# Merging the per-block reciprocal-root activations on EM into whole-width ones in the RWKV pair loop, with new semaphore counts and slots

A Trainium2 kernel in raw Bass, reviewed for correctness before it was run.

## The reference

~~~python
import math
import jax
import jax.numpy as jnp
from jax import lax
import numpy as np
D_MODEL = 1024
BATCH = 1
SEQ = 1024
DEPTH = 1
DEC_BATCH = 8
DEC_SEQ = 1
PAST_LEN = 8192
PAGE_SIZE = 128
RWKV_HEAD_DIM = 64
RWKV_HEADS = D_MODEL // RWKV_HEAD_DIM
RWKV_WIDTH = RWKV_HEADS * RWKV_HEAD_DIM
LORA_DECAY = max(32, int(round(1.8 * D_MODEL ** 0.5 / 32)) * 32)
LORA_ICLR = max(32, int(round(1.8 * D_MODEL ** 0.5 / 32)) * 32)
LORA_VRES = max(32, int(round(1.3 * D_MODEL ** 0.5 / 32)) * 32)
RWKV_GN_EPS = 64e-5
GLA_HEADS = 4
GLA_KEY_WIDTH = D_MODEL // 2
GLA_VAL_WIDTH = D_MODEL
GLA_DK = GLA_KEY_WIDTH // GLA_HEADS
GLA_DV = GLA_VAL_WIDTH // GLA_HEADS
GLA_GATE_RANK = 16
GLA_GATE_NORMALIZER = 16.0
GLA_CHUNK = 64
GLA_NORM_EPS = 1e-5
FFN_HIDDEN = ((((8 * D_MODEL + 2) // 3) + 255) // 256) * 256
NORM_EPS = 1e-6
SHIFT_SIZES = (RWKV_WIDTH, RWKV_WIDTH, RWKV_WIDTH, LORA_DECAY, LORA_ICLR)
REST_SIZES = (GLA_KEY_WIDTH, GLA_KEY_WIDTH, GLA_VAL_WIDTH, GLA_GATE_RANK, D_MODEL, D_MODEL)
N_SHIFT = sum(SHIFT_SIZES)
N_IN = N_SHIFT + sum(REST_SIZES)
kernel_name = "rwkv7_gla_parallel_hybrid_step"
def rmsnorm(x, g, eps=NORM_EPS):
    xf = x.astype(jnp.float32)
    y = xf * lax.rsqrt(jnp.mean(xf * xf, axis=-1, keepdims=True) + eps)
    return (y * g.astype(jnp.float32)).astype(x.dtype)
def split_cols(y, sizes):
    out, start = [], 0
    for s in sizes:
        out.append(y[..., start:start + s])
        start += s
    return out
def token_shift(y, y_prev, mu):
    shifted = jnp.concatenate([y_prev[:, None, :].astype(y.dtype), y[:, :-1]], axis=1)
    return y + mu.astype(y.dtype) * (shifted - y)
def rwkv7_recurrence(r, decay, k, v, kk, a, s0):
    f32 = jnp.float32
    xs = tuple(jnp.swapaxes(t.astype(f32), 0, 1) for t in (r, decay, k, v, kk, a))
    def step(S, inp):
        r_t, w_t, k_t, v_t, kk_t, a_t = inp
        sa = jnp.einsum('bhvk,bhk->bhv', S, -kk_t)
        S = (S * w_t[:, :, None, :]
             + sa[..., None] * (kk_t * a_t)[:, :, None, :]
             + v_t[..., None] * k_t[:, :, None, :])
        o_t = jnp.einsum('bhvk,bhk->bhv', S, r_t)
        return S, o_t
    s_fin, o = lax.scan(step, s0.astype(f32), xs)
    return jnp.swapaxes(o, 0, 1), s_fin
def gla_chunked(q, k, v, log_a, s0):
    f32 = jnp.float32
    B, T, H, _ = q.shape
    DV = v.shape[-1]
    C = math.gcd(T, GLA_CHUNK)
    n = T // C
    def to_chunks(t):
        return t.astype(f32).reshape(B, n, C, H, t.shape[-1]).transpose(1, 0, 3, 2, 4)
    xs = tuple(to_chunks(t) for t in (q, k, v, log_a))
    causal = jnp.tril(jnp.ones((C, C), dtype=bool))
    def step(S, inp):
        qc, kc, vc, gc = inp
        b = jnp.cumsum(gc, axis=2)
        b_last = b[:, :, -1:, :]
        q_dec = qc * jnp.exp(b)
        k_dec = kc * jnp.exp(-b)
        att = jnp.where(causal, jnp.einsum('bhid,bhjd->bhij', q_dec, k_dec), 0.0)
        o = jnp.einsum('bhij,bhjv->bhiv', att, vc) + jnp.einsum('bhid,bhdv->bhiv', q_dec, S)
        S = (S * jnp.exp(b_last)[:, :, 0, :, None]
             + jnp.einsum('bhjd,bhjv->bhdv', kc * jnp.exp(b_last - b), vc))
        return S, o
    s_fin, o = lax.scan(step, s0.astype(f32), xs)
    o = o.transpose(1, 0, 3, 2, 4).reshape(B, T, H, DV)
    return o, s_fin
def hybrid_mixer(xn, prev, v_first, s_wkv0, s_gla0, lp):
    f32 = jnp.float32
    B, T, _ = xn.shape
    proj = xn @ lp['w_in']
    shifted = token_shift(proj[..., :N_SHIFT], prev @ lp['w_in'][:, :N_SHIFT], lp['mu'])
    r, k, v, w_lo, a_lo = split_cols(shifted, SHIFT_SIZES)
    gq, gk, gv, g_lo, gate_a, gate_b = split_cols(proj[..., N_SHIFT:], REST_SIZES)
    hs = (B, T, RWKV_HEADS, RWKV_HEAD_DIM)
    w_log = -jax.nn.softplus(-(lp['w0'] + jnp.tanh(w_lo) @ lp['w2']).astype(f32)) - 0.5
    decay = jnp.exp(-jnp.exp(w_log))
    if v_first is None:
        v_first = v
    else:
        v_lo = token_shift(xn @ lp['vres_w1'], prev @ lp['vres_w1'], lp['vres_mu'])
        v = v + (v_first - v) * jax.nn.sigmoid(lp['vres_v0'] + v_lo @ lp['vres_w2'])
    a = jax.nn.sigmoid((lp['a0'] + a_lo @ lp['a2']).astype(f32))
    kk = (k * lp['k_k']).astype(f32).reshape(hs)
    kk = kk / jnp.maximum(jnp.sqrt(jnp.sum(kk * kk, axis=-1, keepdims=True)), 1e-12)
    k = k.astype(f32) * (1.0 + (a - 1.0) * lp['k_a'].astype(f32))
    r_h = r.astype(f32).reshape(hs)
    k_h = k.reshape(hs)
    v_h = v.astype(f32).reshape(hs)
    o, s_wkv = rwkv7_recurrence(r_h, decay.reshape(hs), k_h, v_h, kk, a.reshape(hs), s_wkv0)
    mean = jnp.mean(o, axis=-1, keepdims=True)
    var = jnp.mean(jnp.square(o - mean), axis=-1, keepdims=True)
    o = ((o - mean) * lax.rsqrt(var + RWKV_GN_EPS) * lp['lnx_g'].astype(f32).reshape(RWKV_HEADS, RWKV_HEAD_DIM)
         + lp['lnx_b'].astype(f32).reshape(RWKV_HEADS, RWKV_HEAD_DIM))
    bonus = jnp.sum(r_h * k_h * lp['r_k'].astype(f32), axis=-1, keepdims=True) * v_h
    rwkv_out = (o + bonus).reshape(B, T, RWKV_WIDTH)
    ks = (B, T, GLA_HEADS, GLA_DK)
    log_a = jax.nn.log_sigmoid((g_lo @ lp['gla_a2'] + lp['gla_ab']).astype(f32)) / GLA_GATE_NORMALIZER
    o_g, s_gla = gla_chunked(gq.reshape(ks) * (GLA_DK ** -0.5), gk.reshape(ks),
                             gv.reshape(B, T, GLA_HEADS, GLA_DV), log_a.reshape(ks), s_gla0)
    o_g = o_g * lax.rsqrt(jnp.mean(o_g * o_g, axis=-1, keepdims=True) + GLA_NORM_EPS) * lp['gla_g'].astype(f32)
    gla_out = o_g.reshape(B, T, GLA_VAL_WIDTH)
    merged = jax.nn.sigmoid(gate_a.astype(f32)) * rwkv_out + jax.nn.sigmoid(gate_b.astype(f32)) * gla_out
    out = merged.astype(xn.dtype) @ lp['w_o']
    return out, xn[:, -1], s_wkv, s_gla, v_first
LAYER_KEYS = {
    'w_in': 'w_in', 'mu': 'mu_shift', 'w0': 'rwkv_w0', 'w2': 'rwkv_w2', 'a0': 'rwkv_a0', 'a2': 'rwkv_a2',
    'k_k': 'rwkv_k_k', 'k_a': 'rwkv_k_a', 'r_k': 'rwkv_r_k', 'lnx_g': 'rwkv_lnx_g', 'lnx_b': 'rwkv_lnx_b',
    'gla_a2': 'gla_a2', 'gla_ab': 'gla_ab', 'gla_g': 'gla_norm_g', 'w_o': 'w_o',
}
VRES_KEYS = {'vres_w1': 'vres_w1', 'vres_mu': 'vres_mu', 'vres_w2': 'vres_w2', 'vres_v0': 'vres_v0'}
def run_group(x, shift_state, wkv_state, gla_state, params):
    h = x
    new_shift, new_wkv, new_gla = [], [], []
    v_first = None
    for l in range(DEPTH):
        lp = {short: params[name][l] for short, name in LAYER_KEYS.items()}
        if l > 0:
            lp.update({short: params[name][l - 1] for short, name in VRES_KEYS.items()})
        xn = rmsnorm(h, params['norm_mix'][l])
        mix, sh, sw, sg, v_first = hybrid_mixer(xn, shift_state[l], v_first, wkv_state[l], gla_state[l], lp)
        h = h + mix.astype(h.dtype)
        xn = rmsnorm(h, params['norm_ffn'][l])
        gate, up = split_cols(xn @ params['ffn_w_gu'][l], (FFN_HIDDEN, FFN_HIDDEN))
        h = h + ((jax.nn.silu(gate) * up) @ params['ffn_w_down'][l]).astype(h.dtype)
        new_shift.append(sh)
        new_wkv.append(sw)
        new_gla.append(sg)
    y = rmsnorm(h, params['norm_final'])
    return y, jnp.stack(new_shift), jnp.stack(new_wkv), jnp.stack(new_gla)
def setup_inputs(seed: int = 0) -> dict:
    key = jax.random.key(seed)
    ks = iter(jax.random.split(key, 40))
    f32 = jnp.float32
    def nrm(shape, scale):
        return jax.random.normal(next(ks), shape, f32) * scale
    def unif(shape, lo, hi):
        return jax.random.uniform(next(ks), shape, f32, lo, hi)
    L, Lv, D = DEPTH, DEPTH - 1, D_MODEL
    return {
        'x_prompt': nrm((BATCH, SEQ, D), 1.0),
        'x_sample': nrm((DEC_BATCH, DEC_SEQ, D), 1.0),
        'state_shift': nrm((L, DEC_BATCH, D), 1.0),
        'state_wkv': nrm((L, DEC_BATCH, RWKV_HEADS, RWKV_HEAD_DIM, RWKV_HEAD_DIM), 0.05),
        'state_gla': nrm((L, DEC_BATCH, GLA_HEADS, GLA_DK, GLA_DV), 0.05),
        'norm_mix': 1.0 + nrm((L, D), 0.05),
        'w_in': nrm((L, D, N_IN), D ** -0.5),
        'mu_shift': unif((L, N_SHIFT), 0.0, 1.0),
        'rwkv_w0': unif((L, RWKV_WIDTH), -6.0, -1.0),
        'rwkv_w2': nrm((L, LORA_DECAY, RWKV_WIDTH), 0.5 * LORA_DECAY ** -0.5),
        'rwkv_a0': nrm((L, RWKV_WIDTH), 0.1),
        'rwkv_a2': nrm((L, LORA_ICLR, RWKV_WIDTH), 0.5 * LORA_ICLR ** -0.5),
        'rwkv_k_k': 0.85 + nrm((L, RWKV_WIDTH), 0.05),
        'rwkv_k_a': 1.0 + nrm((L, RWKV_WIDTH), 0.05),
        'rwkv_r_k': nrm((L, RWKV_HEADS, RWKV_HEAD_DIM), 0.1),
        'rwkv_lnx_g': 1.0 + nrm((L, RWKV_WIDTH), 0.05),
        'rwkv_lnx_b': nrm((L, RWKV_WIDTH), 0.01),
        'vres_w1': nrm((Lv, D, LORA_VRES), D ** -0.5),
        'vres_mu': unif((Lv, LORA_VRES), 0.0, 1.0),
        'vres_w2': nrm((Lv, LORA_VRES, RWKV_WIDTH), 0.5 * LORA_VRES ** -0.5),
        'vres_v0': nrm((Lv, RWKV_WIDTH), 0.1),
        'gla_a2': nrm((L, GLA_GATE_RANK, GLA_KEY_WIDTH), GLA_GATE_RANK ** -0.5),
        'gla_ab': nrm((L, GLA_KEY_WIDTH), 0.01),
        'gla_norm_g': 1.0 + nrm((L, GLA_DV), 0.05),
        'w_o': nrm((L, D, D), D ** -0.5),
        'norm_ffn': 1.0 + nrm((L, D), 0.05),
        'ffn_w_gu': nrm((L, D, 2 * FFN_HIDDEN), D ** -0.5),
        'ffn_w_down': nrm((L, FFN_HIDDEN, D), FFN_HIDDEN ** -0.5),
        'norm_final': 1.0 + nrm((D,), 0.05),
    }
def reference(x_prompt, x_sample, state_shift, state_wkv, state_gla, norm_mix, w_in, mu_shift,
              rwkv_w0, rwkv_w2, rwkv_a0, rwkv_a2, rwkv_k_k, rwkv_k_a, rwkv_r_k, rwkv_lnx_g, rwkv_lnx_b,
              vres_w1, vres_mu, vres_w2, vres_v0, gla_a2, gla_ab, gla_norm_g, w_o, norm_ffn,
              ffn_w_gu, ffn_w_down, norm_final):
    params = {
        'norm_mix': norm_mix, 'w_in': w_in, 'mu_shift': mu_shift,
        'rwkv_w0': rwkv_w0, 'rwkv_w2': rwkv_w2, 'rwkv_a0': rwkv_a0, 'rwkv_a2': rwkv_a2,
        'rwkv_k_k': rwkv_k_k, 'rwkv_k_a': rwkv_k_a, 'rwkv_r_k': rwkv_r_k,
        'rwkv_lnx_g': rwkv_lnx_g, 'rwkv_lnx_b': rwkv_lnx_b,
        'vres_w1': vres_w1, 'vres_mu': vres_mu, 'vres_w2': vres_w2, 'vres_v0': vres_v0,
        'gla_a2': gla_a2, 'gla_ab': gla_ab, 'gla_norm_g': gla_norm_g, 'w_o': w_o,
        'norm_ffn': norm_ffn, 'ffn_w_gu': ffn_w_gu, 'ffn_w_down': ffn_w_down, 'norm_final': norm_final,
    }
    B = x_prompt.shape[0]
    p_shift0 = jnp.zeros((DEPTH, B, D_MODEL), x_prompt.dtype)
    p_wkv0 = jnp.zeros((DEPTH, B, RWKV_HEADS, RWKV_HEAD_DIM, RWKV_HEAD_DIM), jnp.float32)
    p_gla0 = jnp.zeros((DEPTH, B, GLA_HEADS, GLA_DK, GLA_DV), jnp.float32)
    y_prompt, shift_p, wkv_p, gla_p = run_group(x_prompt, p_shift0, p_wkv0, p_gla0, params)
    y_sample, shift_s, wkv_s, gla_s = run_group(x_sample, state_shift, state_wkv, state_gla, params)
    return (y_prompt, y_sample, shift_p, wkv_p, gla_p, shift_s, wkv_s, gla_s)
_drawn_inputs = setup_inputs
def setup_inputs(seed=0):
    import zlib
    import numpy as np
    out = dict(_drawn_inputs(seed))
    spreads = {}
    factors = {'rwkv_lnx_b': 8.0, 'gla_ab': 8.0}
    for name, (base, spread) in spreads.items():
        noise = np.random.default_rng([zlib.crc32(name.encode()), seed]).standard_normal(out[name].shape)
        drawn = base * np.exp(spread * noise) if base else spread * noise
        out[name] = jnp.asarray(drawn.astype(out[name].dtype))
    for name, factor in factors.items():
        out[name] = (out[name] * factor).astype(out[name].dtype)
    return out
~~~

## The kernel before

This version passed the check below.

Parts that the change does not touch are left out, as marked.

~~~python
from contextlib import ExitStack
import concourse.bass as bass
from concourse import mybir
F32 = mybir.dt.float32
F32R = mybir.dt.float32r
I32 = mybir.dt.int32
ACT = mybir.ActivationFunctionType
ALU = mybir.AluOpType
AX_X = mybir.AxisListType.X
P = 128
D = 1024
KT = D // P
T = 1024
NS = 8
TS = T + NS
XC = T + 2 * NS
HD = 64
NP = D // P
CR = 64
NC = T // CR
GH = 4
DK = 128
DV = 256
VT = DV // P
CG = 128
NG = T // CG
F = 2816
FT = F // P
NORM_EPS = 1e-6
GN_EPS = 64e-5
GLA_EPS = 1e-5
GATE_NORM = 16.0
HALF_DECAY = 0.5 * float(2.718281828459045) ** -0.5
XB = [(0, 348), (348, 346), (694, 346)]
XT = [(0, 348), (348, 346), (694, 338)]
TB = [(0, 344), (344, 344), (688, 344)]
PB = [(0, 342), (342, 342), (684, 340)]
LEVELS = [2, 4, 8, 16, 32]
C_ONES, C_BONES, C_ID, C_IDS, C_NIDS = 0, 128, 256, 384, 448
C_MG, C_MK, C_ML, C_M2, C_M2T, C_OFF = 512, 640, 768, 832, 896, 960
C_MGB = C_OFF + 64 * len(LEVELS)
C_OFFB = C_MGB + 128
C_RR = C_OFFB + 128 * len(LEVELS)
C_RG = C_RR + T
C_CAUSAL = C_RG + T
C_DELTA = C_CAUSAL + 128
C_EPS = C_DELTA + NS
NCONST = C_EPS + 3
(P_MUR, P_MUK, P_MUV, P_W0, P_A0, P_KK, P_KA, P_RK, P_LNG, P_LNB) = range(10)
P_CMUR, P_CMUK, P_CMUV, P_HW0, P_HA0, P_CKA = range(10, 16)
NPAR = 16
W_R, W_K, W_V, W_G = 0, 1024, 2048, 3072
W_LORA = 4096
WP = 4224
G_Q, G_K, G_V, G_B = 0, 1024, 2048, 4096
WG = 6144
def hybrid_step(nc, xT, prevT, gains, consts, w_lo, w_glo, mu_lo, w_gla, w_gla2, glapar, w_pair, par,
                gla_s, wkv_s, w_o, w_gu, w_d, yT, shT, wkvp, glap, wkvs, glas):
    with ExitStack() as ctx:
        def rounded(name, off, n):
            with ExitStack() as below:
                if off:
                    below.enter_context(nc.sbuf_tensor(name + "_below", [P, off], F32))
                return below.enter_context(nc.sbuf_tensor(name, [P, n], F32R))
        A0 = 24832 + NCONST + 3 * KT
        A0 += -A0 % 8
        WOUT, WFFN = A0 + 8264, 24832 + C_BONES
        MGHR = [rounded(f"merged_high{kt}", kt * TS, TS) for kt in range(KT)]
        MGLR = [rounded(f"merged_low{kt}", 8320 + kt * TS, TS) for kt in range(KT)]
        WOHR = [rounded(f"wo_high{j}", WOUT + 1024 * j, D) for j in range(2)]
        WOLR = [rounded(f"wo_low{j}", WOUT + 2048 + 1024 * j, D) for j in range(2)]
        XHR = MGHR
        XLR = [rounded(f"x_low{kt}", 8256 + kt * TS, TS) for kt in range(KT)]
        WGHR = [rounded(f"gate_up_high{q}", WFFN + 2048 * q, D) for q in range(2)]
        WGLR = [rounded(f"gate_up_low{q}", WFFN + 2048 * q + 1024, D) for q in range(2)]
        arena = ctx.enter_context(nc.sbuf_tensor("arena", [P, 53200], F32))
        bank = [ctx.enter_context(nc.psum_tensor(f"bank{n}", [P, 512], F32)) for n in range(8)]
        def sem(name):
            return ctx.enter_context(nc.semaphore(name))
# ... lines 80 to 90 left out
        XN = at(0, KT, XC)
        MG = at(8320, KT, TS)
        WB = at(16576, WG)
        PAR = at(22720, NP, NPAR)
        MULO = at(22880, 2)
        GPAR = at(22882, GH + VT)
        CUR = at(22890, 24)
        GCUR = at(22914, 1)
        LO = at(22920, XC)
        SMALL = 23960
        CON = at(24832, NCONST)
        ONES = CON[:, C_ONES:C_ONES + 128]
        BONES = CON[:, C_BONES:C_BONES + 128]
        IDF = CON[:, C_ID:C_ID + 128]
        IDS = CON[:, C_IDS:C_IDS + 64]
        NIDS = CON[:, C_NIDS:C_NIDS + 64]
        GAINS = at(24832 + NCONST, 3, KT)
        EPS = [CON[:, C_EPS + j:C_EPS + j + 1] for j in range(3)]
        N_SQ = [at(A0 + 1032 * j, TS) for j in range(2)]
        N_RS = at(A0 + 2064, TS)
        N_WLO = at(A0 + 3096, KT, 128)
        N_T0 = at(A0 + 4120, 1 + XC)
        N_WGLO = at(A0 + 5168, KT, 16)
# ... lines 114 to 119 left out
        GLO = at(take(XC), XC)
        E0 = at(take(TS), TS)
        LA = at(take(TS), TS)
        GB = at(take(T), T)
        EPG = at(take(T), T)
        EMG = at(take(T), T)
        GK_ = at(take(TS), TS)
        GQ_ = at(take(TS), TS)
        TGB = at(take(2 * TS), VT, TS)
        VTM = at(take(9 * DV), 9, DV)
        ATT = at(take(T), NG, CG)
        KTM = at(take(T), NG, CG)
        OG = at(take(2 * TS), VT, TS)
        SP = [at(take(DV), DV) for _ in range(2)]
        SF = at(take(DV), DV)
        GSQ = at(take(2 * TS), VT, TS)
        GS0 = at(take(NS * DV), NS, DV)
        VEXP = at(take(NS * DV), NS, DV)
        GKS = at(take(128), 128)
        GA2 = at(take(128), 128)
        GDM = at(take(NG), NG)
        GDE = at(take(NG), NG)
        GF = at(take(NG), NG)
        GAS = at(take(NS), NS)
# ... lines 144 to 147 left out
        X_ = at(t0ofs, NC, CR)
        kofs = take(TS)
        K = at(kofs, TS)
        R = at(take(TS), TS)
        V = at(take(TS), TS)
        aofs = take(TS)
        A = at(aofs, TS)
        BE = at(aofs, T)
        PPB = [at(aofs + 1024 * j, 8, 2 * CR) for j in range(2)]
        KE = at(take(T), T)
        ldofs = take(TS)
        LD = at(ldofs, TS)
        B = at(ldofs, T)
        PP = at(ldofs, NC, CR)
        KP = at(take(TS), TS)
        KP_END = o
        EM = at(take(TS), TS)
        epofs = take(NC * 65)
        EP = at(epofs, NC, 65)
        GTB = [at(epofs, 8, 2 * CR), at(16576 + WP, 8, 2 * CR)]
        RK = at(take(TS), TS)
        TG = at(take(TS), TS)
        O = at(take(T), T)
        AR = at(take(2 * T), NC, 2, CR)
        GT = at(take(T), NC, CR)
        AK = at(take(2 * T), NC, 2, CR)
        Y = at(take(T), NC, CR)
        YB = [at(take(T), 8, 2 * CR), CON[:, C_RG:C_RG + T].rearrange("p (a b) -> p a b", b=2 * CR)]
        VTT = at(take(T), NC, CR)
        KTT = at(take(T), NC, CR)
        BTT = at(take(T), NC, CR)
        SS = [at(take(HD), HD) for _ in range(2)]
        SD = at(take(HD), HD)
        RH = at(take(HD), HD)
        U = at(take(HD), HD)
        DC = at(take(NC), NC)
        LNP = at(take(2), 2)
        pair_end = o
        assert max(gla_end, pair_end) <= 53200, (gla_end, pair_end)
        Q_R, Q_KP, Q_V, Q_KK, Q_KA, Q_W = range(6)
        SV = at(SMALL, 6, NP, NS)
        SB = at(SMALL + 384, NP, NS)
        STG = at(SMALL + 448, NP, NS)
        SO = at(SMALL + 512, NP, NS)
        SM_END = SMALL + 576
# ... lines 193 to 197 left out
        QQ = at(s_, 6, HD)
        SA = at(s_ + 384, HD)
        OO = at(s_ + 448, HD)
        ST = at(s_ + 512, 8)
        O2 = at(s_ + 520, 2 * HD)
        OSQ = at(s_ + 648, HD)
        assert s_ + 712 <= 22720 and KP_END >= A0 + 8192
        MGH = at(0, KT, TS)
        assert KP_END == WOUT
        f_ = WOUT
        WOH = [at(f_ + 1024 * j, KT, 128) for j in range(2)]
        WOL = [at(f_ + 2048 + 1024 * j, KT, 128) for j in range(2)]
        F_SQ = [at(A0 + TS * kt, TS) for kt in range(KT)]
        F_RS = at(f_ + 4096, TS)
        XH = at(0, KT, TS)
        XL = at(8256, KT, TS)
        H = at(16576, KT, TS)
        w_ = WFFN
        WGH = [at(w_ + 2048 * j, KT, 128) for j in range(2)]
        WGL = [at(w_ + 2048 * j + 1024, KT, 128) for j in range(2)]
        assert C_BONES + 4096 <= C_EPS and C_ONES + 128 <= C_BONES
        f0 = A0
        ACTV = at(f0, FT, TS)
        assert f0 + FT * TS <= 53200, f0
        KH = FT // 2
        WD0 = [at(w_ + 2048 * j, KH, 128) for j in range(2)]
        WD = [at(8320 + 4096, FT, 128), at(8320, FT, 128)]
        Y_SQ = [at(TS * kt, TS) for kt in range(KT)]
        Y_RS = at(WFFN, TS)
# ... lines 227 to 316 left out
        J_NORM, J_LO, J_GLO = 1, 2, 3
        J_GLA, PER_GLA = 3, 6
        J_PAIR, PER_PAIR = J_GLA + GH * PER_GLA, 10
        J_WO = J_PAIR + NP * PER_PAIR
        J_N2 = J_WO + KT + 1
        J_FFN = J_N2
        J_DOWN = J_FFN + 2 * FT
        J_N3 = J_DOWN + KT + 1
        SLOTS = 3 * NC
        PRODUCTS = [(job, b, kt, n) for job, n in (("W", 1), ("A", 1), ("K", KT), ("R", KT), ("N", 1), ("V", KT))
# ... lines 327 to 330 left out
        JOB = {"W": 1, "A": 2, "K": 3, "R": 4, "N": 5, "V": 6}
        def base(i):
            return J_PAIR if isinstance(i, int) and i == 0 else i * PER_PAIR + (J_PAIR - 2)
        YBANK = (7, 4)
# ... lines 335 to 416 left out
        def _(pe):
# ... lines 418 to 430 left out
            for kt in range(KT):
                pe.wait_ge(sq_ready, kt + 1)
                for b, (c0, n) in enumerate(TB):
                    last = mm(bank[b][:, 0:n], ONES, N_SQ[kt % 2][:, c0:c0 + n], kt == 0, kt == KT - 1)
                    if kt == KT - 1:
# ... lines 436 to 443 left out
            with pe.Fori(0, GH) as h:
                j0 = h * PER_GLA + J_GLA
                gate(gw_loaded, h * 32 + 32)
                gate(g_head, h + 1)
                for b, (c0, n) in enumerate(XT):
                    gate(out_of[b], j0)
                    mm(bank[b][:, 0:n], GA2[0:16, :], GLO[0:16, c0:c0 + n], True, True).then_inc(done[b], 1)
                for vt in range(VT):
                    project(lambda kt: WB[:, G_B + vt * 1024 + kt * 128:G_B + vt * 1024 + kt * 128 + 128],
                            XN, XT, j0 + (1 + vt))
                for tt in range(9):
                    rows = P if tt < 8 else NS
# ... lines 456 to 460 left out
                    last.then_inc(g_vps, 1)
                project(lambda kt: WB[:, G_K + kt * 128:G_K + kt * 128 + 128], XN, XT, j0 + 3)
                project(lambda kt: WB[:, G_Q + kt * 128:G_Q + kt * 128 + 128], XN, XT, j0 + 4)
                for q in range(2):
                    if q == 0:
                        gate(out_of[2], j0 + 4)
                    else:
                        gate(g_ktm, h * 2 + 1)
# ... lines 469 to 473 left out
                    if q == 0:
                        gate(out_of[2], j0 + 5)
                    else:
                        gate(g_am, h * 2 + 1)
# ... lines 478 to 510 left out
                gate(g_sq, h + 1)
                for b, (c0, n) in enumerate(TB):
                    gate(out_of[b], j0 + 5)
                    for vt in range(VT):
                        last = mm(bank[b][:, 0:n], ONES, GSQ[:, vt, c0:c0 + n], vt == 0, vt == VT - 1)
                    last.then_inc(done[b], 1)
            HALVES = [slice(64 * e, 64 * e + 64) for e in range(2)]
            def projection(i, m):
                job, b, kt, count = PRODUCTS[m]
                c0, n = {"W": XT, "A": XT, "N": TB}.get(job, XB)[b]
                if m == 0:
                    gate(pw, i * 16 + 16)
                if job == "N" and b == 0:
                    gate(ksq, i + 1)
                if kt == 0:
                    gate(out_of[b], base(i) + (JOB[job] - 1))
                if job in "WA":
                    r = HALVES["WA".index(job)]
                    last = mm(bank[b][:, 0:n], WB[r, W_LORA:W_LORA + 128], LO[r, c0:c0 + n], True, True)
                elif job == "N":
                    last = mm(bank[b][:, 0:n], BONES, EM[:, c0:c0 + n], True, True)
                else:
                    w = {"K": W_K, "R": W_R, "V": W_V}[job] + kt * 128
# ... lines 534 to 536 left out
            def chunk_step(i, c, stage):
                S = SS[c % 2]
# ... lines 539 to 575 left out
            def chunk_products(i, previous):
                job = base(i) + 6
                gate(gram_in, i * 4 + 2)
                for n_, (src, idn) in enumerate(((KE, IDS), (BE, NIDS), (V, IDS))):
                    if n_ == 1 and previous:
                        head_sums(O, PB, job)
                        job = job + 1
                    if n_ == 2:
                        for b in range(3):
                            gate(out_of[b], base(i) + JOB["V"])
                    for hf in range(2):
                        m = 2 * n_ + hf
# ... lines 588 to 615 left out
                if previous:
                    gate(var_sq, i)
                    head_sums(EM[:, 0:T], PB, job)
                    job = job + 1
                gate(tr_ready, i * 6 + 6)
                LAST = len(LEVELS) - 1
                for lv in range(len(LEVELS)):
# ... lines 623 to 637 left out
                    if lv == LAST:
                        gate(rkr, i + 1)
                        head_sums(RK, TB, job + 1)
                    for hf in range(2):
                        if lv < LAST:
# ... lines 643 to 675 left out
            pe.wait_ge(o_ready, 2 * NP)
            head_sums(O, PB, J_WO - 2)
            pe.wait_ge(var_sq, NP)
            head_sums(EM[:, 0:T], PB, J_WO - 1)
            pe.wait_ge(so_ready, 2)
            mm(bank[4][:, 0:64], O2[0:64, :], CON[0:64, C_ID:C_ID + 64], True, True).then_inc(so_done, 1)
# ... lines 682 to 690 left out
            with pe.Fori(0, KT // 2) as g:
                for j in range(2):
                    gate(wo_lo, g * 2 + (j + 1))
                    for b, (c0, n) in enumerate(TB):
                        gate(out_of[b], g * 2 + (J_WO + j))
                        split_products(b, n, WOHR[j], WOLR[j], MGHR, MGLR, c0)
            def mean_square(sq, bufs, before):
                for kt in range(KT):
                    pe.wait_ge(sq, kt + 1)
                    for b, (c0, n) in enumerate(TB):
                        if kt == 0:
                            pe.wait_ge(out_of[b], before)
# ... lines 703 to 707 left out
            with pe.Fori(0, FT) as ft:
                for q in range(2):
                    gate(gu_lo, ft * 2 + (q + 1))
                    for b, (c0, n) in enumerate(TB):
                        gate(out_of[b], ft * 2 + (J_FFN + q))
                        split_products(b, n, WGHR[q], WGLR[q], XHR, XLR, c0)
            for j in range(2):
                pe.wait_ge(wd0_loaded[j], 16)
                for b, (c0, n) in enumerate(TB):
                    if j == 0:
                        pe.wait_ge(out_of[b], J_DOWN)
# ... lines 719 to 723 left out
            def down(m, odd, loads):
                gate(wd_loaded[odd], loads)
                for b, (c0, n) in enumerate(TB):
                    gate(out_of[b], m + J_DOWN)
                    for kt in range(FT):
# ... lines 729 to 736 left out
        def _(act):
            def f(out, in_, func, bias=0.0, scale=1.0):
                return nc.scalar.activation(out, in_, func, bias=bias, scale=scale)
            for kt in range(KT):
                if kt == 0:
# ... lines 742 to 746 left out
            act.wait_ge(par_loaded, 16 * 5)
            for b, (c0, n) in enumerate(TB):
                act.wait_ge(done[b], J_NORM)
                f(N_RS[:, c0:c0 + n], bank[b][:, 0:n], ACT.Ln, EPS[0], 1.0 / D).then_inc(out_of[b], 1)
            for b in range(3):
                act.wait_ge(out_of[b], J_NORM)
            f(N_RS, N_RS, ACT.Exp, scale=-0.5).then_inc(rs_ready, 1)
            for b, (c0, n) in enumerate(XB):
                act.wait_ge(done[b], J_LO)
                f(N_T0[:, 1 + c0:1 + c0 + n], bank[b][:, 0:n], ACT.Copy, scale=MULO[:, 0:1]).then_inc(mu_ready, 1)
            for b, (c0, n) in enumerate(XB):
                act.wait_ge(done[b], J_GLO)
# ... lines 759 to 761 left out
            with act.Fori(0, GH) as h:
                j0 = h * PER_GLA + J_GLA
                act.wait_ge(g_head, h + 1)
                for b, (c0, n) in enumerate(XT):
                    act.wait_ge(done[b], j0 + 1)
                    f(E0[:, c0:c0 + n], bank[b][:, 0:n], ACT.Abs, GCUR).then_inc(g_abs, 1)
                act.wait_ge(g_abs, h * 3 + 3)
                f(E0, E0, ACT.Exp, scale=-1.0).then_inc(a_step, 1)
                act.wait_ge(a_step, h + 2)
                f(E0, E0, ACT.Ln, bias=1.0).then_inc(g_ln, 1)
                for vt in range(VT):
                    for b, (c0, n) in enumerate(XT):
                        act.wait_ge(done[b], j0 + (2 + vt))
                        f(TGB[:, vt, c0:c0 + n], bank[b][:, 0:n], ACT.Tanh, scale=0.5).then_inc(out_of[b], 1)
                act.wait_ge(g_scan, h + 1)
                f(EPG, GB, ACT.Exp, scale=1.0 / GATE_NORM).then_inc(g_exp, 1)
                f(EMG, GB, ACT.Exp, scale=-1.0 / GATE_NORM).then_inc(g_exp, 1)
                f(GDM, GDE, ACT.Exp, scale=1.0 / GATE_NORM).then_inc(g_exp, 1)
                f(GAS, LA[:, T:TS], ACT.Exp, scale=1.0 / GATE_NORM).then_inc(g_exp, 1)
                for tt in range(9):
                    rows = P if tt < 8 else NS
# ... lines 783 to 787 left out
                for c in range(NG):
                    act.wait_ge(g_sp, h * (NG + 1) + (c + 1))
                    f(SF, SP[c % 2], ACT.Copy, scale=GF[:, c:c + 1]).then_inc(g_sf, 1)
                    act.wait_ge(g_ops, h * NG + (c + 1))
                    nc.scalar.copy(OG[:, :, c * CG:(c + 1) * CG],
# ... lines 793 to 798 left out
                f(GSQ, OG, ACT.Square).then_inc(g_sq, 1)
                for b, (c0, n) in enumerate(TB):
                    act.wait_ge(done[b], j0 + 6)
                    f(E0[:, c0:c0 + n], bank[b][:, 0:n], ACT.Ln, EPS[2], 1.0 / DV).then_inc(out_of[b], 1)
                for b in range(3):
                    act.wait_ge(out_of[b], j0 + 6)
                f(E0, E0, ACT.Exp, scale=-0.5).then_inc(g_rt, 1)
            def first_phase(i, s):
                j0 = base(i)
                def tanh(dst, job, b, bias):
                    c0, n = XT[b]
                    act.wait_ge(done[b], j0 + JOB[job])
                    f(dst[:, c0:c0 + n], bank[b][:, 0:n], ACT.Tanh, CUR[:, bias:bias + 1], 0.5).then_inc(out_of[b], 1)
                def mix(job, b, mu):
                    c0, n = XB[b]
                    act.wait_ge(done[b], j0 + JOB[job])
                    if job != "K" and b == 0:
                        act.wait_ge(out_of[2], j0 + (4 if job == "V" else 3))
                    f(T0[:, 1 + c0:1 + c0 + n], bank[b][:, 0:n], ACT.Copy, scale=CUR[:, mu:mu + 1]).then_inc(mu_ready, 1)
                def squares_of_k():
                    act.wait_ge(out_of[2], j0 + 3)
                    f(EM, K, ACT.Square, scale=CUR[:, P_KK:P_KK + 1]).then_inc(ksq, 1)
                def inverse_length(b):
                    c0, n = TB[b]
                    act.wait_ge(out_of[b], base(i) + JOB["N"])
                    f(EM[:, c0:c0 + n], EM[:, c0:c0 + n], ACT.Ln).then_inc(kln, 1)
                    act.wait_ge(kln, i * 3 + (b + 1))
                    f(EM[:, c0:c0 + n], EM[:, c0:c0 + n], ACT.Exp, scale=-0.5).then_inc(knorm, 1)
                def decays():
                    act.wait_ge(ldr, i + 1)
                    f(EP[:, :, 1:65], B.rearrange("p (c t) -> p c t", t=CR), ACT.Exp).then_inc(ept, 1)
                    f(SV[:, Q_W, i, :], LD[:, T:TS], ACT.Exp).then_inc(ept, 1)
                def inverse_decays():
                    act.wait_ge(kk_ready, i + 1)
                    f(EM[:, 0:T], B, ACT.Exp, scale=-1.0).then_inc(ept, 1)
                for b in range(3):
                    if s == ends["W", b] + 1:
                        tanh(LD, "W", b, P_HW0)
                    if s == ends["A", b] + 1:
                        tanh(A, "A", b, P_HA0)
                    for job, mu in (("K", P_MUK), ("R", P_MUR), ("V", P_MUV)):
                        if s == ends[job, b] + 1:
                            mix(job, b, mu)
                    if s == ends["N", 2] + 3 + b:
                        inverse_length(b)
                if s == ends["A", 2] + 3:
                    decays()
                if s == ends["K", 2] + 2:
                    squares_of_k()
                if s == ends["N", 2] + 8:
                    inverse_decays()
            def chunk_side(i, s):
                c = s // 3
                if s % 3 == 0:
                    act.wait_ge(s_ready, i * (NC + 1) + (c + 1))
                    f(SD, SS[c % 2], ACT.Copy, scale=DC[:, c:c + 1]).then_inc(s_scaled, 1)
                if s % 3 == 2 and c % 8 == 7:
                    act.wait_ge(o_done, i * NC + (c + 1))
                    nc.scalar.copy(O[:, (c - 7) * CR:(c + 1) * CR], bank[6 + c // 8][:, :]).then_inc(o_ready, 1)
            def norm_square(i, job):
                act.wait_ge(out_of[2], job)
                f(EM[:, 0:T], O, ACT.Square).then_inc(var_sq, 1)
            def norm_root(i, job):
                for b, (c0, n) in enumerate(PB):
                    act.wait_ge(done[b], job)
                    f(EM[:, c0:c0 + n], bank[b][:, 0:n], ACT.Ln, EPS[1], 1.0 / HD).then_inc(out_of[b], 1)
                for b, (c0, n) in enumerate(PB):
                    act.wait_ge(out_of[b], job)
                    f(EM[:, c0:c0 + n], EM[:, c0:c0 + n], ACT.Exp, scale=-0.5).then_inc(dev_ready, 1)
            def second_phase(i, previous):
                job = base(i) + 6
                for n_, dst in enumerate((KTT, BTT, VTT)):
                    for hf in range(2):
                        m = 2 * n_ + hf
                        act.wait_ge(tr_done, i * 6 + (m + 1))
                        nc.scalar.copy(dst[:, 8 * hf:8 * hf + 8, :].rearrange("p a b -> p (a b)"),
                                       bank[6 + m % 2][:, :]).then_inc(tr_ready, 1)
                if previous:
                    norm_square(i, job + 1)
                    norm_root(i, job + 2)
                    job = job + 2
                for lv in range(len(LEVELS) + 1):
                    for hf in range(2):
                        act.wait_ge(inv_yr, i * 11 + (1 if lv == 0 else 2 * lv + hf))
                        for e in range(2):
                            r = slice(64 * e, 64 * e + 64)
                            nc.scalar.copy(YB[hf][r, :, r], Y[r, 8 * hf:8 * hf + 8, :]).then_inc(inv_yb, 1)
                    for b, (c0, n) in enumerate(XT):
# ... lines 887 to 890 left out
                        act.wait_ge(done[b], job + 1)
                        f(TG[:, c0:c0 + n], bank[b][:, 0:n], ACT.Tanh, scale=0.5).then_inc(out_of[b], 1)
            act.wait_ge(p_start, 1)
            for s in range(SLOTS):
# ... lines 895 to 930 left out
            def inverse_roots(dst, job):
                for b, (c0, n) in enumerate(TB):
                    act.wait_ge(done[b], job)
                    f(dst[:, c0:c0 + n], bank[b][:, 0:n], ACT.Ln, EPS[0], 1.0 / D).then_inc(out_of[b], 1)
                for b, (c0, n) in enumerate(TB):
                    act.wait_ge(out_of[b], job)
                    f(dst[:, c0:c0 + n], dst[:, c0:c0 + n], ACT.Exp, scale=-0.5).then_inc(rs_ready, 1)
            for kt in range(KT):
                if kt + 2 < KT:
# ... lines 940 to 945 left out
            def silu(ft):
                for b, (c0, n) in enumerate(TB):
                    act.wait_ge(done[b], ft * 2 + (J_FFN + 1))
                    f(ACTV[:, ft, c0:c0 + n], bank[b][:, 0:n], ACT.Silu).then_inc(out_of[b], 1)
# ... lines 950 to 964 left out
        def _(dve):
            V_ = nc.vector
# ... lines 967 to 971 left out
            def loop_step(i, per):
                base, n = steps[0], [0]
                def inner(ins):
                    ins.then_inc(v_step, 1)
                    n[0] += 1
                    dve.wait_ge(v_step, i * per + (base + n[0]))
                def end(passes):
                    assert n[0] == per, n[0]
                    steps[0] = base + per * passes
                return inner, end
            def over(a, n):
# ... lines 983 to 1013 left out
            with dve.Fori(0, GH) as h:
                st, end = loop_step(h, 9)
                j0 = h * PER_GLA + J_GLA
                V_.memset(SP[0], 0.0).then_inc(g_sp, 1)
                V_.tensor_copy(GCUR, GPAR[:, bass.ds(h, 1)]).then_inc(g_head, 1)
                dve.wait_ge(g_head, h + 1)
                for b, (c0, n) in enumerate(XT):
                    dve.wait_ge(g_abs, h * 3 + (b + 1))
                    V_.tensor_scalar(LA[:, c0:c0 + n], bank[b][:, 0:n], GCUR, 0.0, ALU.add, ALU.min).then_inc(out_of[b], 1)
                dve.wait_ge(out_of[2], j0 + 1)
                dve.wait_ge(g_ln, h + 1)
                st(V_.tensor_tensor(LA, LA, E0, ALU.subtract))
# ... lines 1026 to 1033 left out
                for b, (c0, n) in enumerate(XT):
                    dve.wait_ge(done[b], j0 + 4)
                    m = min(n, T - c0)
                    ins = V_.tensor_tensor(GK_[:, c0:c0 + m], bank[b][:, 0:m], EMG[:, c0:c0 + m], ALU.mult)
# ... lines 1038 to 1040 left out
                for b, (c0, n) in enumerate(XT):
                    dve.wait_ge(done[b], j0 + 5)
                    m = min(n, T - c0)
                    ins = V_.scalar_tensor_tensor(GQ_[:, c0:c0 + m], bank[b][:, 0:m], DK ** -0.5, EPG[:, c0:c0 + m],
# ... lines 1045 to 1082 left out
            def first_phase(i, s, st):
                j0 = base(i)
                mu0 = i * 9 + 3
                def log_decay():
                    for b in range(3):
                        dve.wait_ge(out_of[b], j0 + 1)
                    st(V_.tensor_scalar(LD, LD, -HALF_DECAY, -HALF_DECAY, ALU.mult, ALU.add))
                    V_.tensor_tensor_scan(B, CON[:, C_RR:C_RR + T], B, 0.0, ALU.mult, ALU.add).then_inc(ldr, 1)
                def rate():
                    for b in range(3):
                        dve.wait_ge(out_of[b], j0 + 2)
                    st(V_.tensor_scalar(A, A, 0.5, 0.5, ALU.mult, ALU.add))
                    st(V_.tensor_scalar(KP, A, par1(P_KA), par1(P_CKA), ALU.mult, ALU.add))
                def shift_block(dst, job, b, rest):
                    c0, n = XB[b]
                    dve.wait_ge(mu_ready, mu0 + (3 * "KRV".index(job) + b + 1))
                    m = min(n, T - c0)
                    ins = V_.scalar_tensor_tensor(dst[:, c0:c0 + m], bank[b][:, 0:m], par1(rest), T0[:, c0:c0 + m],
                                                  ALU.mult, ALU.add)
                    if b == 2:
                        ins = V_.scalar_tensor_tensor(dst[:, T:TS], bank[b][:, T - c0:TS - c0], par1(rest),
                                                      T0[:, 1 + TS:1 + XC], ALU.mult, ALU.add)
                    ins.then_inc(out_of[b], 1)
                def scale_k():
                    dve.wait_ge(out_of[2], j0 + 3)
                    st(V_.tensor_tensor(KP, KP, K, ALU.mult))
                def bound_k(b):
                    c0, n = TB[b]
                    dve.wait_ge(done[b], j0 + JOB["N"])
                    V_.tensor_scalar(EM[:, c0:c0 + n], bank[b][:, 0:n], 1e-24, None, ALU.max).then_inc(out_of[b], 1)
                def kk():
                    dve.wait_ge(knorm, i * 3 + 3)
                    V_.scalar_tensor_tensor(K, K, par1(P_KK), EM, ALU.mult, ALU.mult).then_inc(kk_ready, 1)
                    dve.wait_ge(kk_ready, i + 1)
                    st(V_.tensor_tensor(A, K, A, ALU.mult))
                def decayed_keys():
                    dve.wait_ge(ept, i * 3 + 3)
                    V_.tensor_tensor(KE, KP[:, 0:T], EM[:, 0:T], ALU.mult).then_inc(gram_in, 1)
                    V_.tensor_tensor(BE, BE, EM[:, 0:T], ALU.mult).then_inc(gram_in, 1)
                for b in range(3):
                    for dst, job, rest in ((K, "K", P_CMUK), (R, "R", P_CMUR), (V, "V", P_CMUV)):
                        if s == ends[job, b] + 1:
                            shift_block(dst, job, b, rest)
                    if s == ends["N", b] + 1:
                        bound_k(b)
                if s == ends["W", 2] + 2:
                    log_decay()
                if s == ends["A", 2] + 4:
                    rate()
                if s == ends["K", 2] + 2:
                    scale_k()
                if s == ends["N", 2] + 7:
                    kk()
                if s == ends["N", 2] + 10:
                    decayed_keys()
            def chunk_side(i, s):
                c = s // 3
                if s % 3 == 0:
                    dve.wait_ge(rhs_done, i * NC + (c + 1))
                    V_.tensor_copy(RH, bank[3][:, 0:HD]).then_inc(rhs_ready, 1)
                if s % 3 == 1:
                    dve.wait_ge(u_done, i * NC + (c + 1))
                    V_.tensor_copy(U, bank[4][:, 0:HD]).then_inc(u_ready, 1)
                if s % 3 == 2:
                    dve.wait_ge(s_done, i * NC + (c + 1))
                    dve.wait_ge(s_scaled, i * NC + (c + 1))
                    V_.scalar_tensor_tensor(SS[(c + 1) % 2], bank[5][:, 0:HD], DC[:, c:c + 1], SD,
                                            ALU.mult, ALU.add).then_inc(s_ready, 1)
            def centre(i, job, st):
                st(V_.tensor_copy(LNP, PAR[:, i, P_LNG:P_LNG + 2]))
                dve.wait_ge(o_ready, i * 2 + 2)
                for b, (c0, n) in enumerate(PB):
                    dve.wait_ge(done[b], job)
                    V_.scalar_tensor_tensor(O[:, c0:c0 + n], bank[b][:, 0:n], -1.0 / HD, O[:, c0:c0 + n],
                                            ALU.mult, ALU.add).then_inc(out_of[b], 1)
            def merge(i, job, part, st):
                if part < 3:
                    c0, n = PB[part]
                    dve.wait_ge(dev_ready, i * 3 + (part + 1))
                    st(V_.tensor_tensor(O[:, c0:c0 + n], O[:, c0:c0 + n], EM[:, c0:c0 + n], ALU.mult))
                if part == 3:
                    st(V_.tensor_scalar(O, O, LNP[:, 0:1], LNP[:, 1:2], ALU.mult, ALU.add))
                    st(V_.tensor_tensor(O, O, RK[:, 0:T], ALU.add))
                if part == 4:
                    st(V_.scalar_tensor_tensor(O, TG[:, 0:T], 1.0, O, ALU.add, ALU.mult))
                    st(V_.tensor_copy(STG[:, i, :], TG[:, T:TS]))
                    st(V_.tensor_copy(SB[:, i, :], RK[:, T:TS]))
                    V_.tensor_tensor(MG[:, i, 0:T], MG[:, i, 0:T], O, ALU.add).then_inc(merged, 1)
            def second_phase(i, previous, st):
                job = base(i) + 6
                if previous:
                    dve.wait_ge(o_done, i * NC)
                    dve.wait_ge(s_ready, i * (NC + 1))
                K3 = K[:, 0:T].rearrange("p (c t) -> p c t", t=CR)
                R3 = R[:, 0:T].rearrange("p (c t) -> p c t", t=CR)
                V_.tensor_tensor(AR[:, :, 0, :], K3, EP[:, :, 0:CR], ALU.mult).then_inc(gram_in, 1)
                V_.tensor_tensor(AR[:, :, 1, :], R3, EP[:, :, 1:CR + 1], ALU.mult).then_inc(gram_in, 1)
                st(V_.tensor_copy(DC, EP[:, :, CR]))
                if previous:
                    centre(i - 1, job + 1, st)
                    job = job + 2
                dve.wait_ge(out_of[2], base(i) + JOB["V"])
                for q, src in ((Q_R, R), (Q_KP, KP), (Q_KK, K), (Q_KA, A), (Q_V, V)):
                    st(V_.tensor_copy(SV[:, q, i, :], src[:, T:TS]))
# ... lines 1187 to 1207 left out
                for lv in range(len(LEVELS)):
# ... lines 1209 to 1223 left out
                    if lv == len(LEVELS) - 1:
                        for b, (c0, n) in enumerate(TB):
                            dve.wait_ge(done[b], job + 2)
                            V_.tensor_tensor(RK[:, c0:c0 + n], bank[b][:, 0:n], V[:, c0:c0 + n],
# ... lines 1228 to 1262 left out
            centre(NP - 1, J_WO - 1, step)
            for part in range(5):
                merge(NP - 1, J_WO, part, step)
            dve.wait_ge(s_stored, 16 * NP)
            dve.wait_ge(merged, NP)
# ... lines 1268 to 1310 left out
            for m in range(KT):
                if m + 1 < KT:
                    wo_low(m + 1)
                for b, (c0, n) in enumerate(TB):
                    dve.wait_ge(done[b], m + (J_WO + 1))
                    V_.scalar_tensor_tensor(H[:, m, c0:c0 + n], bank[b][:, 0:n], 0.5, H[:, m, c0:c0 + n],
# ... lines 1317 to 1320 left out
            def up(ft):
                for b, (c0, n) in enumerate(TB):
                    dve.wait_ge(out_of[b], ft * 2 + (J_FFN + 1))
                    dve.wait_ge(done[b], ft * 2 + (J_FFN + 2))
# ... lines 1325 to 1340 left out
            with dve.Fori(0, KT) as m:
                for b, (c0, n) in enumerate(TB):
                    dve.wait_ge(done[b], m + (J_DOWN + 1))
                    V_.tensor_tensor(H[:, m, c0:c0 + n], bank[b][:, 0:n], H[:, m, c0:c0 + n],
# ... lines 1345 to 1349 left out
def constants():
# ... lines 1351 to 1364 left out
    c[:, C_MGB:C_MGB + 128] = head & np.tile(strict, (1, 2))
# ... lines 1366 to 1370 left out
    for n, m in enumerate(LEVELS):
        off = (t[:, None] // (2 * m) == j[None] // (2 * m)) & (t[:, None] // m > j[None] // m)
        c[:, C_OFF + 64 * n:C_OFF + 64 * n + 64] = off
        c[:, C_OFFB + 128 * n:C_OFFB + 128 * n + 128] = head & np.tile(off, (1, 2))
# ... lines 1375 to 1380 left out
def kernel(**inputs):
# ... lines 1382 to 1425 left out
    args = [nc.dram_tensor("in_" + k, v.shape, F32, kind="ExternalInput").ap() for k, v in ins.items()]
    args += [nc.dram_tensor("out_" + k, s, F32, kind="ExternalOutput").ap() for k, s in outs.items()]
# ... lines 1428 to 1439 left out
~~~

## The change

The key normaliser and the group-norm root each ran their ScalarE passes on EM in three column blocks. The change runs Ln and Exp of the key length once over all of EM, and the group-norm Exp once over `EM[:, 0:T]`, so the fixed cost of several ACTIVATE instructions is saved per pair. `kln`, `knorm` and `dev_ready` now count one per pair. The dependent steps `kk`, `inverse_decays` and `decayed_keys` move to earlier slots because the chain is shorter.

~~~diff
--- before.py
+++ after.py
@@ -817,14 +817,14 @@
                     f(T0[:, 1 + c0:1 + c0 + n], bank[b][:, 0:n], ACT.Copy, scale=CUR[:, mu:mu + 1]).then_inc(mu_ready, 1)
                 def squares_of_k():
                     act.wait_ge(out_of[2], j0 + 3)
                     f(EM, K, ACT.Square, scale=CUR[:, P_KK:P_KK + 1]).then_inc(ksq, 1)
-                def inverse_length(b):
-                    c0, n = TB[b]
-                    act.wait_ge(out_of[b], base(i) + JOB["N"])
-                    f(EM[:, c0:c0 + n], EM[:, c0:c0 + n], ACT.Ln).then_inc(kln, 1)
-                    act.wait_ge(kln, i * 3 + (b + 1))
-                    f(EM[:, c0:c0 + n], EM[:, c0:c0 + n], ACT.Exp, scale=-0.5).then_inc(knorm, 1)
+                def inverse_length():
+                    for b in range(3):
+                        act.wait_ge(out_of[b], j0 + JOB["N"])
+                    f(EM, EM, ACT.Ln).then_inc(kln, 1)
+                    act.wait_ge(kln, i + 1)
+                    f(EM, EM, ACT.Exp, scale=-0.5).then_inc(knorm, 1)
                 def decays():
                     act.wait_ge(ldr, i + 1)
                     f(EP[:, :, 1:65], B.rearrange("p (c t) -> p c t", t=CR), ACT.Exp).then_inc(ept, 1)
                     f(SV[:, Q_W, i, :], LD[:, T:TS], ACT.Exp).then_inc(ept, 1)
@@ -838,15 +838,15 @@
                         tanh(A, "A", b, P_HA0)
                     for job, mu in (("K", P_MUK), ("R", P_MUR), ("V", P_MUV)):
                         if s == ends[job, b] + 1:
                             mix(job, b, mu)
-                    if s == ends["N", 2] + 3 + b:
-                        inverse_length(b)
                 if s == ends["A", 2] + 3:
                     decays()
                 if s == ends["K", 2] + 2:
                     squares_of_k()
-                if s == ends["N", 2] + 8:
+                if s == ends["N", 2] + 2:
+                    inverse_length()
+                if s == ends["N", 2] + 7:
                     inverse_decays()
             def chunk_side(i, s):
                 c = s // 3
                 if s % 3 == 0:
@@ -861,11 +861,11 @@
             def norm_root(i, job):
                 for b, (c0, n) in enumerate(PB):
                     act.wait_ge(done[b], job)
                     f(EM[:, c0:c0 + n], bank[b][:, 0:n], ACT.Ln, EPS[1], 1.0 / HD).then_inc(out_of[b], 1)
-                for b, (c0, n) in enumerate(PB):
+                for b in range(3):
                     act.wait_ge(out_of[b], job)
-                    f(EM[:, c0:c0 + n], EM[:, c0:c0 + n], ACT.Exp, scale=-0.5).then_inc(dev_ready, 1)
+                f(EM[:, 0:T], EM[:, 0:T], ACT.Exp, scale=-0.5).then_inc(dev_ready, 1)
             def second_phase(i, previous):
                 job = base(i) + 6
                 for n_, dst in enumerate((KTT, BTT, VTT)):
                     for hf in range(2):
@@ -1110,9 +1110,9 @@
                     c0, n = TB[b]
                     dve.wait_ge(done[b], j0 + JOB["N"])
                     V_.tensor_scalar(EM[:, c0:c0 + n], bank[b][:, 0:n], 1e-24, None, ALU.max).then_inc(out_of[b], 1)
                 def kk():
-                    dve.wait_ge(knorm, i * 3 + 3)
+                    dve.wait_ge(knorm, i + 1)
                     V_.scalar_tensor_tensor(K, K, par1(P_KK), EM, ALU.mult, ALU.mult).then_inc(kk_ready, 1)
                     dve.wait_ge(kk_ready, i + 1)
                     st(V_.tensor_tensor(A, K, A, ALU.mult))
                 def decayed_keys():
@@ -1130,11 +1130,11 @@
                 if s == ends["A", 2] + 4:
                     rate()
                 if s == ends["K", 2] + 2:
                     scale_k()
-                if s == ends["N", 2] + 7:
+                if s == ends["N", 2] + 5:
                     kk()
-                if s == ends["N", 2] + 10:
+                if s == ends["N", 2] + 9:
                     decayed_keys()
             def chunk_side(i, s):
                 c = s // 3
                 if s % 3 == 0:
@@ -1157,9 +1157,9 @@
                                             ALU.mult, ALU.add).then_inc(out_of[b], 1)
             def merge(i, job, part, st):
                 if part < 3:
                     c0, n = PB[part]
-                    dve.wait_ge(dev_ready, i * 3 + (part + 1))
+                    dve.wait_ge(dev_ready, i + 1)
                     st(V_.tensor_tensor(O[:, c0:c0 + n], O[:, c0:c0 + n], EM[:, c0:c0 + n], ALU.mult))
                 if part == 3:
                     st(V_.tensor_scalar(O, O, LNP[:, 0:1], LNP[:, 1:2], ALU.mult, ALU.add))
                     st(V_.tensor_tensor(O, O, RK[:, 0:T], ALU.add))
~~~

## The check

The check is the build for the chip, then a run in the instruction-level simulator with its race detector on. The run must end, and the outputs must be finite and agree with the reference within bounds. The ways it can end:

A. it passes
B. a data race: two accesses to the same memory (SBUF, PSUM or DRAM) that nothing orders, a PSUM bank conflict among them
C. a semaphore race: a wait that different increments can meet, or an increment or clear that is not ordered with a wait and can change what the wait sees
D. deadlock or hang: instructions wait on each other for ever, whether the build finds the cycle, the simulator stops, or the run times out
E. NaN or inf turns up in an output or on the way
F. wrong values: finite, but they differ from the reference by more than the check allows
G. a read of memory that was never written or still holds another tile's data, or an access out of bounds
H. the build refuses the kernel: no space, an operand or instruction that the hardware rules do not allow, or a check of the builder such as low-precision accumulation
I. the chip stops the program with an error

## The review, before the run

**EM in the key normaliser.** `squares_of_k` writes EM on ScalarE. TensorE reads it for job N after `gate(ksq, i + 1)`. VectorE then writes the bounded sums into the same columns after `done[b] >= j0 + 5`, with `.then_inc(out_of[b], 1)`.

The new Ln covers all 1032 columns, so it needs all three blocks. The code waits for each: `for b in range(3): act.wait_ge(out_of[b], j0 + JOB["N"])`. TB is 344 + 344 + 344 = 1032 = TS, so no column is unwritten and the eight sample columns are included. `j0` is `base(i)`, so the target is the old one.

The counters cannot reach that value early. Per pair, `out_of[b]` climbs W=1, A=2, K=3, R=4, N=5, V=6, and V's matmul is gated on N's evacuation.

**Ln to Exp.** This is a read after write on one engine. `then_inc(kln, 1)` followed by `act.wait_ge(kln, i + 1)` orders it. There is one increment per pair, so pair i ends at i + 1.

**Exp to kk.** `knorm` gets one increment per pair, and VectorE waits `knorm, i + 1`. A stale `i * 3 + 3` would hang, but it was changed. `kk` reads EM and signals `kk_ready`. `inverse_decays` waits for that before overwriting `EM[:, 0:T]`. `decayed_keys` waits `ept, i * 3 + 3`; `ept` still gets two increments from `decays` and one from `inverse_decays`.

**Slots.** With N2 standing for `ends["N", 2]`:
- VectorE's `bound_k(2)` is at N2+1 and ScalarE's `inverse_length` at N2+2.
- VectorE's `kk` is at N2+5 and ScalarE's `inverse_decays` at N2+7.
- VectorE's `decayed_keys` is at N2+9.

Each consumer is in a strictly later slot than its producer. The other ScalarE waits on VectorE shown here (`ldr`, K and R evacuation, `s_ready`) also point to earlier slots. VectorE waits on ScalarE in the same slot only for `mu_ready`, and `mix` precedes `inverse_length` and `inverse_decays` inside `first_phase`. No cycle appears. The last step moved from +10 to +9, so it cannot fall off the 48 slots.

**Group norm.** Three Ln instructions still evacuate banks 0 to 2 into EM, each after `done[b] >= job`, when TensorE has finished reading that block of squares. The single Exp waits for all three of ScalarE's own `out_of[b]` increments. PB is 342 + 342 + 340 = 1024 = T, exactly the Exp's width.

`dev_ready` rises once per `norm_root`. That call runs when `previous` is set, so `merge(i - 1, ...)` sees index 0 with count 1, and the tail `merge(NP - 1, ...)` needs NP. All three parts wait for the same value, and none multiplies by an unfinished root.

**EM reuse after merge.** The next ScalarE writer is `squares_of_k`, which waits for K's evacuation on VectorE. That comes after the merge multiplies, each closed by `st`. This is unchanged.

**Loop step counts.** The number of `st` calls is the same. `kk` keeps its one and `merge` keeps its own, so `assert n[0] == per` still holds. Counts follow trace order, so moving `kk` is harmless.

**K, A and KP.** `scale_k` reads K at K2+2, well before `kk` rewrites it. `squares_of_k` also reads K, and it precedes `kk` through `ksq`, TensorE, `bound_k` and `knorm`. A is finished by `rate`, whose steps are waited on.

**Build and numerics.** There are no new shapes, dtypes or allocations. `wait_ge` with `i + 1` already exists for `ldr` and `kk_ready`. Each element gets the same Ln and Exp with the same scale, and the 1e-24 floor keeps Ln finite.

**Least trusted place.** Some code is not shown. A remaining wait on `dev_ready`, `knorm` or `kln` at the old threefold count would hang. The visible TensorE uses gate on `var_sq`, `ksq`, `rkr` and `out_of`, none of which changed, and TensorE never consumes EM after the roots.

Chances: A 93%, B 2%, C 1%, D 2.5%, E 0.3%, F 0.7%, G 0.2%, H 0.2%, I 0.1%.

Forecast: A

## The result

The version passed the check.

## Which parts matter

Each of these was run through the same check:

- the change without its part at lines 865 to 867 (from `for b, (c0, n) in enumerate(PB):`) of the kernel before: failed with a data race ("RaceCondition: Single-core race (core 0) / READ(arena) without proper synchronization with prior op WRITE(arena) which is DVE instruction #1451, but this READ is only synchronized with DVE instructions through #1450. / Prior Instruction I-5831 : DVE TensorScalarPtr wait:S[bank0_done]>=106 out=[dt.float32@arena_set+41496:[[53200, 128], [1, 342]]] in=[dt.float32@bank0_set:[[512, 128], [1, 342]], -0.015625, dt.float32@arena_set+41496:[[53200, 128], [1, 342]]] op0=AluOpType.mult reverse0=False op1=AluOpType.add reverse1=False apply_transpose=False is_tensor_")
- the change without its part at lines 1114 to 1114 (from `dve.wait_ge(knorm, i * 3 + 3)`) of the kernel before: deadlocked ("DeadlockException: Deadlock detected! / simulate(): machine quiescent with 19 timeline(s) still parked — deadlock: /   core 0 I-266: parked on SemWait { wait: SyncWait { sync_type: semaphore, id: 181, ant_name: Some("state_ready"), wait_mode: sem_ge_reg, wait_value: None, wait_reg: Some("Pool_tmp_263") }, receive_overhead_ns: 8 }")

## Why

**The group-norm root and `dev_ready`.** `norm_root` now issues one Exp on `EM[:, 0:T]` after waiting for `out_of[b]` at `job` for all three blocks, so it follows its own three Ln instructions. It increments `dev_ready` once per pair. `merge` waits `dve.wait_ge(dev_ready, i + 1)`, so the count for pair i is reached only by that pair's Exp.

This wait also orders O. `centre` writes O on VectorE and signals only `out_of[b]`. `merge` reads O on the same engine. In the tail, where `merge` follows `centre` directly, only its own `dev_ready` wait stands between. The path runs from `centre`'s `out_of` increments to the squares on ScalarE, the sums on TensorE, Ln, Exp, `dev_ready` and back to VectorE.

The first run with a part left out shows this. It kept the old loop of three Exp instructions, and so three increments per pair, against the new wait. From the second pair on, earlier increments already meet `i + 1`.

The report's prior write waits for `bank0_done` at 106 and multiplies by -0.015625, which is -1/64. `J_PAIR` is 3 + 4 × 6 = 27, so `J_WO` is 27 + 8 × 10 = 107. The write is therefore block 0 of the tail call `centre(NP - 1, J_WO - 1, step)`.

The tail merge waits for 8, while seven earlier pairs alone had given 21. Nothing held the read of O, and the tool says it was synchronised only through #1450. The message is cut before it names the reader. That it is `merge`'s multiply is inferred: the ScalarE square of O waits `out_of[2]` at the same job, which covers `centre`'s last block. In the loop, `second_phase` runs five `st` copies into SV after `centre`, and their waits stand between `centre` and any later `merge`; the tail has none. That fits the tail being named, but the loop's `merge` calls are left out, so it is not settled.

**`knorm`.** `inverse_length` increments it once per pair, and `kk` waits `knorm, i + 1`. The second run kept `i * 3 + 3`. In code order on ScalarE, `inverse_length` stands at `ends["N", 2] + 2` and `inverse_decays` at +7. On VectorE, `kk` stands at +5 and `decayed_keys` at +9.

With the old target, pair 0 needs 3 and gets 1, so VectorE stops in `kk`, before `kk_ready`. ScalarE then stops in `inverse_decays` on `kk_ready`. The next `knorm` increment belongs to the next pair, behind that wait, so it can never come. The tool names I-266 parked on `state_ready` with a Pool register. That reads as a downstream victim, and its place in the code is left out.

**EM in the key normaliser.** The wide Ln reads all 1032 columns. It waits for all three `out_of[b]` at `j0 + JOB["N"]`, the increments that `bound_k` makes after writing each block. TB covers 344 × 3 = 1032. Waiting for block 2 alone would lean on VectorE's order for the other two; not run. The Exp waits `kln, i + 1`, met once per pair.

**EM overwritten by `inverse_decays`.** It waits `kk_ready, i + 1`, set by the instruction that reads EM. `decayed_keys` waits `ept, i * 3 + 3`, fed by three unchanged increments. The waits, not the slot numbers, carry the order between engines; the slots have to keep each engine's own code order valid, as with `scale_k` and `rate` before `kk`, and avoid a cycle between engines.

**Not settled.** No run left out the slot moves, the `inverse_length` part or the new `dev_ready` wait alone. An old `dev_ready` target should stop VectorE at pair 0, part 1, which needs 2 and gets 1; not run.

## On a chip

The pass leaves open what the wider activations save in time: the Trainium skill's page "ScalarE: Activation LUTs" gives each ACTIVATE a fixed cost besides its per-element cost, but no timing of this kernel is shown. The wait that orders O should not be dropped on a chip either, since the skill's page "VectorE: DVE Perf Modes" says the drain between Vector instructions does not make a same-engine read after write safe. That page measured stale reads between consecutive instructions and found none with one instruction in between; whether the spacing here would give stale data was not run.

## The review in hindsight

The forecast A was right. The step that decided it was pairing each changed increment with its wait: "`knorm` gets one increment per pair, and VectorE waits `knorm, i + 1`. A stale `i * 3 + 3` would hang, but it was changed." The second run confirmed that hang.

There is one real gap. For the group norm the review closed `dev_ready` only on EM: "none multiplies by an unfinished root". It did not notice that the same wait orders `centre`'s write of O before `merge` reads O on the same engine. The first run failed on that buffer. The code shows it: `centre` ends its three writes with `.then_inc(out_of[b], 1)` and not `st`, and the tail calls `merge`, which reads O straight after its `dev_ready` wait, right after `centre`.

The closing doubt also looked in one direction, at a wait left too high, which hangs. A producer left with too many increments meets the wait early, which is a race where nothing else orders the accesses that the wait guards. The new code has neither, so the answer did not change.

## What to carry to other kernels

When several instructions are merged into one and their semaphore's count per trip changes, check both sides. The runs showed that a wait left at the old higher count deadlocks, and that a producer left with the old extra increments meets the wait with earlier trips' counts and races where nothing else orders the accesses. List every buffer a wait protects, including ones the waiting engine wrote itself, because a same-engine read after write on VectorE needs a wait as well. A deadlock report may name a waiter far downstream, so look for the first count that cannot be reached.
